# A change to a kernel

A Trainium2 kernel in raw Bass. Each change is traced through the code before it is run; then its result is given, and at the end why.

## The inputs

From the reference program:

~~~python
D_MODEL = 1024
BATCH = 1
SEQ = 256
DEPTH = 1
DEC_BATCH = 8
DEC_SEQ = 4
PAST_LEN = 1024
PAGE_SIZE = 128
SSD_HEADS = 16
SSD_HEAD_DIM = 64
SSD_WIDTH = SSD_HEADS * SSD_HEAD_DIM
SSD_GROUPS = 2
SSD_STATE = 128
SSD_CHUNK = 128
CONV_WIDTH = 4
CONV_CH = SSD_WIDTH + 2 * SSD_GROUPS * SSD_STATE
ATT_HEADS = 8
ATT_HEAD_DIM = 64
ATT_WIDTH = ATT_HEADS * ATT_HEAD_DIM
MOBA_BLOCK = 256
MOBA_TOPK = 3
MOBA_QBLOCK = 32
REL_BUCKETS = 32
REL_MAX_DIST = 128
MIX_WIDTH = SSD_WIDTH + ATT_WIDTH
SPLIT_IDX = [SSD_WIDTH, SSD_WIDTH + CONV_CH, SSD_WIDTH + CONV_CH + SSD_HEADS,
             SSD_WIDTH + CONV_CH + SSD_HEADS + ATT_WIDTH,
             SSD_WIDTH + CONV_CH + SSD_HEADS + 2 * ATT_WIDTH]
IN_PROJ = SSD_WIDTH + CONV_CH + SSD_HEADS + 3 * ATT_WIDTH
MEM_LEN = 256
CA_HEADS = 4
CA_HEAD_DIM = 128
CA_WIDTH = CA_HEADS * CA_HEAD_DIM
FF = 4 * D_MODEL
EPS = 1e-5
kernel_name = 'hymba_ssd_moba_memory_decoder_step'
~~~

The reference program's inputs, by name, type and shape:

~~~text
x_prompt: float32 [1, 256, 1024]
x_sample: float32 [8, 4, 1024]
cache_k: float32 [1, 80, 128, 8, 64]
cache_v: float32 [1, 80, 128, 8, 64]
cache_mem_k: float32 [1, 8, 256, 4, 128]
cache_mem_v: float32 [1, 8, 256, 4, 128]
state_conv: float32 [1, 8, 3, 1536]
state_ssm: float32 [1, 8, 16, 64, 128]
page_table: int32 [8, 8]
mem_prompt: float32 [1, 256, 1024]
norm_mix: float32 [1, 1024]
w_in: float32 [1, 1024, 4112]
conv_w: float32 [1, 4, 1536]
conv_b: float32 [1, 1536]
dt_bias: float32 [1, 16]
a_log: float32 [1, 16]
d_skip: float32 [1, 16]
ssd_norm: float32 [1, 1024]
rel_bias: float32 [32, 8]
w_out: float32 [1, 1536, 1024]
norm_ca: float32 [1, 1024]
norm_mem: float32 [1, 1024]
w_ca_q: float32 [1, 1024, 512]
w_ca_kv: float32 [1, 1024, 1024]
w_ca_o: float32 [1, 512, 1024]
norm_mlp: float32 [1, 1024]
w_up: float32 [1, 1024, 4096]
w_down: float32 [1, 4096, 1024]
norm_final: float32 [1024]
~~~

## The kernel

This version passes the check below. Parts that the changes do not touch are left out, as marked.

~~~python
import math
from contextlib import ExitStack
import numpy as np
import concourse.bass as bass
from concourse import mybir
F32 = mybir.dt.float32
I32 = mybir.dt.int32
ALU = mybir.AluOpType
ACT = mybir.ActivationFunctionType
AX = mybir.AxisListType
ds = bass.ds
P = 128
D = 1024
DT = D // P
NP_ = 256
NB, NI = 8, 4
NS = NB * NI
T = NP_ + NS
H, DH = 8, 64
# ... lines 20 to 26 left out
PAST = 1024
PAGE = 128
NPAGE = PAST // PAGE
BUCKETS, MAXD = 32, 128
EPS = 1e-5
NEG = -1e30
SLOTS = 4
G = 2
GB = NB // G
# ... lines 36 to 51 left out
def constants():
# ... lines 53 to 62 left out
        for key in range(PAST):
# ... lines 64 to 79 left out
    own = np.full((P, G, NS), NEG, f)
    for g in range(G):
        for tok in range(NS):
            own[(g * GB + b4 == tok // NI) & (tok % NI <= i), g, tok] = 0
    c["mask_own"] = own.reshape(P, G * NS)
# ... lines 85 to 87 left out
    c["pair_of"] = (h // 2 == np.arange(DT)[None, :]).astype(f)
    return c
def make_plan():
    seq = []
    def pair(kind, n):
        seq.append(("tile", kind, n, 0))
        seq.append(("tile", kind, n, 1))
    def tile(kind, n, half):
        seq.append(("tile", kind, n, half))
    def unit(*a):
# ... lines 98 to 121 stand in the diff
    unit("K", 1, 1)
    pair("x", 1)
    unit("K", 1, 2)
    pair("x", 2)
    unit("K", 1, 3)
    item("own", 1)
    pair("x", 3)
    item("probs", 0)
    pair("x", 4)
    unit("ST", 0)
    unit("ST", 1)
    pair("x", 5)
# ... lines 134 to 239 left out
    unit("MV", 1)
    item("heads_end", "cross")
    item("pvend", 3)
    for n in range(4):
        pair("cao", n)
    item("ss", "mlp")
    return seq
SEQ = make_plan()
NORM = {"x": 0, "mem": 1, "ssd": 2, "ca": 3, "mlp": 4}
NORMS = list(NORM)
BLOCK, TILE, UNIT, TURN = {}, {}, {}, {}
for s in SEQ:
# ... lines 252 to 254 left out
        TILE[s[1:4]] = len(TILE)
    elif s[0] == "dt":
        TILE["dt"] = len(TILE)
# ... lines 258 to 264 stand in the diff
        EVICT[s[1:4]] = len(EVICT)
    elif s[0] == "dt":
        EVICT["dt"] = len(EVICT)
    elif s[0] == "ss":
        for kind, name in HELD.items():
            if name == s[1]:
                for half in range(2):
# ... lines 272 to 278 stand in the diff
HEAD0 = {"self": 0, "cross": H}
CHUNKS = [2, 0, 1]
PLACE = {q: p for p, q in enumerate(CHUNKS)}
# ... lines 282 to 286 left out
TURN_KEYS, EVICTOR, PLACE_OF = [], {}, {}
def turn(key, engine=None):
    if engine is None:
        engine = "act" if sum(1 for k in TURN_KEYS if k in FREELY) % 2 == 0 else "dve"
        FREELY.add(key)
    TURN[key] = len(TURN)
    EVICTOR[key] = engine
    PLACE_OF[key] = sum(1 for k in TURN_KEYS if EVICTOR[k] == engine) + 1
    TURN_KEYS.append(key)
FREELY = set()
def plan_turns():
    for c in range(DT):
        turn(("x", c))
# ... lines 300 to 312 stand in the diff
            for g in range(*s[1:]):
                turn(("ktok", g)), turn(("vtok", g))
        elif s[0] == "mtok":
            for g in range(2):
                turn(("mktok", g)), turn(("mvtok", g))
        elif s[0] == "own":
            turn(s)
        elif s[0] == "probs":
            turn(("probs", s[1], 0))
            if s[1] < 2:
                turn(("probs", s[1], 1)), turn(("probs", s[1], 2))
        elif s[0] == "pvend":
            turn(("ohead", s[1]))
        elif s[0] == "cv":
            for i in range(3):
                turn(("cvout", i))
        elif s[0] == "tok":
            q = s[1]
            turn(("dtok", q)), turn(("xtok", q, 0)), turn(("xtok", q, 1)), turn(("btok", q))
# ... lines 332 to 381 left out
def build(nc, I, O, scratch):
    ctx = ExitStack()
    with ctx:
        def sb(name, shape, dt=F32):
            return ctx.enter_context(nc.sbuf_tensor(name, shape, dt))
        def sem(name):
            return ctx.enter_context(nc.semaphore(name))
        ps = ctx.enter_context(nc.psum_tensor("ps", [P, 8, 512], F32))
        ident = sb("ident", [P, P])
# ... lines 391 to 397 left out
        pages = sb("pages", [1, NB * NPAGE], I32)
# ... lines 399 to 401 left out
        wring = sb("wring", [P, SLOTS, 2048])
        wdt = sb("wdt", [P, DT, SH])
        big = sb("big", [P, 2 * 4096 + DT * T])
# ... lines 405 to 416 left out
        mkv = sb("mkv", [P, 2048])
        memkT = mkv[:, 0:1024].rearrange("p (c t) -> p c t", c=4)
        memvtok = mkv[:, 1024:2048].rearrange("p (c t) -> p c t", c=2)
        qs = sb("qs", [P, 4, NB, 32])
        sq, acc, rstd = sb("sq", [P, 2, T]), sb("acc", [P, 2, T]), sb("rstd", [P, T])
        rmem = sb("rmem", [P, NP_])
# ... lines 423 to 431 left out
        biasS = tmp[:, 0:PAST + NS]
        xpad_at, ssd_at = PAST + NS, PAST + NS + XT * XPAD
        xpad = tmp[:, xpad_at:ssd_at].rearrange("p (c t) -> p c t", c=XT)
        memw = tmp[:, xpad_at:xpad_at + 2048].rearrange("p (c t) -> p c t", c=DT)
        vTm = tmp[:, xpad_at + 2048:xpad_at + 3072].rearrange("p (c t) -> p c t", c=4)
# ... lines 437 to 443 stand in the diff
        dts_rows = part(4 * T)
        cvin = part(1536)[0:NB * 3, :]
        CS = tmp[:, 0:1024].rearrange("p (s t) -> p s t", s=2)
# ... lines 447 to 482 left out
        dec = sb("dec", [P, DT, NB + 1])
# ... lines 484 to 486 left out
        xKT = part(2 * 1024).rearrange("p (s b t) -> p s b t", s=2, b=GB)
# ... lines 488 to 492 left out
        fnorm = mkv[:, 0:1024]
# ... lines 494 to 497 left out
        parts = xcf[:, 2048:3200].rearrange("p (s u t) -> p s u t", s=2, u=4)
        vtokf = vtok[:, :, :].rearrange("p g n -> p (g n)")
        hw_sums = [vtokf[:, 576 * i:576 * i + 576].rearrange("p (k t) -> p k t", k=4) for i in range(2)]\
# ... lines 501 to 511 stand in the diff
        ssT = [rhs4[:, 1, :], E4[:, 1, :], ssT2, ebuf] + [bbdf[:, 512 * i:512 * i + 512] for i in range(4)]
        own_raw = sb("own_raw", [P, NS])
        def sm(s, a, b):
            return small[:, 24 * s + a:24 * s + b]
        x_in, ident_in, vec_in, const_in = sem("x_in"), sem("ident_in"), sem("vec_in"), sem("const_in")
        mem_in, cv_in, tab_in, pages_in = sem("mem_in"), sem("cv_in"), sem("tab_in"), sem("pages_in")
        dtw_in, fnorm_in = sem("dtw_in"), sem("fnorm_in")
        bias_in = [sem(f"bias_in{i}") for i in range(2)]
        landed = [sem(f"landed{i}") for i in range(SLOTS)]
        kv_in = [sem(f"kv_in{i}") for i in range(2)]
        dense_ps, dense_out = sem("dense_ps"), sem("dense_out")
        chunk_used = sem("chunk_used")
# ... lines 524 to 530 stand in the diff
        v_used, pv_ps, pv_out, heads_out = sem("v_used"), sem("pv_ps"), sem("pv_out"), sem("heads_out")
        dve_step, act_step, pool_step = sem("dve_step"), sem("act_step"), sem("pool_step")
        phase, stores, cv_out, y0_out, sf_out = sem("phase"), sem("stores"), sem("cv_out"), sem("y0_out"), sem("sf_out")
        st_out = [sem(f"st_out{i}") for i in range(G)]
        kst_out = [sem(f"kst_out{i}") for i in range(5)]
        dt_abs, dt_exp, dt_done, alog_exp = sem("dt_abs"), sem("dt_exp"), sem("dt_done"), sem("alog_exp")
        cg_made = sem("cg_made")
        xw_made, rhs_made, mix_made, cs_made = sem("xw_made"), sem("rhs_made"), sem("mix_made"), sem("cs_made")
        y_used, state_made, cz_made = sem("y_used"), sem("state_made"), sem("cz_made")
        bbd_made, ys_made, ssT_used = sem("bbd_made"), sem("ys_made"), sem("ssT_used")
        z_scaled, z_silu = sem("z_scaled"), sem("z_silu")
        p_scores, p_bound, p_exp, p_probs = sem("p_scores"), sem("p_bound"), sem("p_exp"), sem("p_probs")
        ff_done, fin_root, fin_out = sem("ff_done"), sem("fin_root"), sem("fin_out")
        ws_made, hs_made, fs_made, p1_made, relu_done = sem("ws_made"), sem("hs_made"), sem("fs_made"), sem("p1_made"), sem("relu_done")
# ... lines 545 to 551 stand in the diff
                turned(e, TURN_KEYS[u])
        def in_ps(e, key):
            e.wait_ge(turn_ps, TURN[key] + 1)
        def kv_ready(e, unit):
            n = UNIT[unit]
            e.wait_ge(kv_in[n % 2], sum(KV_DMAS[m] * 16 for m in range(n % 2, n + 1, 2)))
# ... lines 558 to 560 left out
        def tile_done(e, key):
            e.wait_ge(dense_out, EVICT[key] + 1)
        def tile_bank_free(e, key):
            if IN_BANK[key]:
                tile_done(e, IN_BANK[key])
        first_slot = N_BLOCKS % SLOTS
        loads_before = [sum(1 for g in range(N_BLOCKS) if g % SLOTS == (first_slot + j) % SLOTS) for j in range(SLOTS)]
# ... lines 568 to 592 left out
        def _(sp):
            def load_block(g):
                key = BLOCKS[g]
                if g >= SLOTS:
                    sp.wait_ge(dense_ps, TILE[BLOCKS[g - SLOTS] + (1,)] + 1)
                k = K_TILES[key[0]]
                sp.dma_start(wring[:, g % SLOTS, 0:k * 256].rearrange("p (k n) -> p k n", k=k),
                             block_source(*key)).then_inc(landed[g % SLOTS], 16)
            def slot_free(n):
# ... lines 602 to 604 left out
                if old[0] in ("K", "MK"):
                    sp.wait_ge(turn_ps, TURN[(old, 3, 1)] + 1)
                elif old[0] in ("V", "MV"):
                    sp.wait_ge(v_used, V_ORDER[old] + 1)
                else:
                    sp.wait_ge(st_out[old[1]], 16 * GB)
            def load_unit(n):
                u = UNITS[n]
                slot_free(n)
# ... lines 614 to 624 stand in the diff
                        sp.dma_start(dst[:, b], cache[u[1] * GB + b].rearrange("(c p) n -> p c n", p=P))\
                            .then_inc(kv_in[n % 2], 16)
                else:
                    for b in range(GB):
# ... lines 629 to 655 stand in the diff
                sp.dma_start(dst[:, :], I[name]).then_inc(const_in, 16)
# ... lines 657 to 669 stand in the diff
                    if g + SLOTS < N_BLOCKS:
                        load_block(g + SLOTS)
                elif s == ("sums", 0):
                    load_unit(UNIT[("V", 0, 0)])
                elif s == ("seg", 0, 1):
                    load_unit(UNIT[("V", 0, 1)])
                elif s[0] == "unit" and s[1] != "ST" and UNIT[s[1:]] + 2 < len(UNITS):
                    load_unit(UNIT[s[1:]] + 2)
            up, down = I["w_up"], I["w_down"]
            def load_up(n):
                s = chunk_slot(n)
                sp.dma_start(wring[:, s, :].rearrange("p (k n) -> p k n", k=DT),
                             up[:, 256 * n:256 * n + 256].rearrange("(k p) n -> p k n", p=P)).then_inc(landed[s], 16)
            def load_down(m, j):
                s = chunk_slot(N_UP + 4 * m + j)
                sp.dma_start(wring[:, s, :].rearrange("p (k n) -> p k n", k=DT),
                             down[1024 * j:1024 * (j + 1), 256 * m:256 * m + 256].rearrange("(k p) n -> p k n", p=P))\
                    .then_inc(landed[s], 16)
            for n in range(N_UP):
                if n < SLOTS:
                    old = BLOCKS[N_BLOCKS - SLOTS + n]
                    sp.wait_ge(dense_ps, TILE[old + (1,)] + 1)
# ... lines 692 to 701 left out
        def _(pool):
# ... lines 703 to 712 left out
            def add_squares(name, n):
                k = NORM[name]
                for c in range(DT):
                    m = 8 * k + c
                    pool.wait_ge(sq_done, m + 1)
                    a = acc[:, k % 2, 0:n]
                    if c == 0:
                        if name == "ssd":
                            in_ps(pool, ("dtok", CHUNKS[2]))
                        elif k >= 2:
                            in_ps(pool, ("ss", NORMS[k - 2]))
                        pool.tensor_copy(a, sq[:, m % 2, 0:n]).then_inc(acc_done, 1)
                    else:
                        pool.wait_ge(acc_done, m)
                        pool.tensor_tensor(a, a, sq[:, m % 2, 0:n], ALU.add).then_inc(acc_done, 1)
# ... lines 728 to 732 left out
            def load_bias(x):
                for q in range(2):
                    pool.dma_start(biasP[:, x % 2, q], bass.AP(scratch.tensor, x * 512 + q * P, [[1, P], [1, 256]]))\
                        .then_inc(bias_in[x % 2], 16)
            def store_states(h):
                src = kvring[:, UNIT[("ST", h)] % 2].rearrange("p b a (c n) -> p b (a c) n", n=SN)
                turned(pool, ("up", 8 * h + 7))
# ... lines 740 to 747 stand in the diff
                    load_bias(0), load_bias(1)
                elif s[0:2] == ("head", "self") and s[2] + 2 < H:
                    pool.wait_ge(p_bound, s[2] + 1)
# ... lines 751 to 762 left out
                elif s[0] == "hist":
                    in_ps(pool, ("mvtok", 1))
# ... lines 765 to 813 left out
                elif s[0] == "meet":
                    pool.wait_ge(stores, n_stores[0])
                    for done in st_out:
                        pool.wait_ge(done, 16 * GB)
# ... lines 818 to 841 left out
        def _(pe):
            def transposes(key, pieces):
# ... lines 844 to 847 left out
                last.then_inc(turn_ps, 1)
            def transposes_in(key, pieces, n):
# ... lines 850 to 852 left out
                last.then_inc(turn_ps, 1)
            def tile(kind, n, half):
                key, slot = (kind, n, half), BLOCK[(kind, n)] % SLOTS
                first = n == 0 and half == 0
                tile_bank_free(pe, key)
                block_ready(pe, (kind, n))
                if kind == "oa" and first:
                    for x in range(H):
                        turned(pe, ("pv", "self", x))
                    pe.wait_ge(heads_out, 2)
                if kind == "cao" and first:
                    for x in range(CROSS):
                        turned(pe, ("pv", "cross", x))
                    pe.wait_ge(scores_used, 4)
                    pe.wait_ge(heads_out, 4)
                for k in range(K_TILES[kind]):
                    if first and kind == "qk":
                        pe.wait_ge(hw_done, k + 1)
                    elif first and kind == "caq":
                        pe.wait_ge(hw_done, 8 + k + 1)
                    elif first and kind == "m":
                        pe.wait_ge(memw_done, k + 1)
                    elif first and kind == "oz":
                        pe.wait_ge(z_scaled, k + 1)
                    if kind == "m":
                        rhs, width = memw[:, k, :], NP_
                    elif kind == "oz":
                        rhs, width = z[:, k, :], T
                    elif kind in ("oa", "cao"):
                        rhs, width = attT[:, k, :], T
                    else:
                        rhs, width = hw[:, k, :], T
                    w = wring[:, slot, k * 256 + half * P:k * 256 + half * P + P]
                    last = pe.matmul(ps[:, BANK[key], 0:width], w, rhs, start=(k == 0), stop=(k == K_TILES[kind] - 1))
                last.then_inc(dense_ps, 1)
            def k_unit(u):
# ... lines 889 to 896 left out
                for c in range(4):
# ... lines 898 to 900 left out
                    turned(pe, (u, c, 0))
                    turned(pe, (u, c, 1))
                    if c == 0 and not cross and u[1:] == (1, 0):
# ... lines 904 to 910 stand in the diff
                    for b in range(GB):
                        last = pe.matmul(ps[32 * b:32 * b + 32, bk, lo:lo + 256], qs[:, c, u[1] * GB + b, :],
                                         (xKT if cross else KT_)[:, step % 2, b, :], start=(c == 0), stop=(c == 3),
                                         tile_position=(0, 32 * b))
                    last.then_inc(kt_used, 1)
            def v_unit(u):
# ... lines 917 to 919 left out
                first = cross or u[2] == 0
                if first and s:
                    pe.wait_ge(pv_out, s)
                if first:
# ... lines 924 to 945 left out
            def head_scores(kind, x):
                if kind == "self":
# ... lines 948 to 952 left out
                    last.then_inc(turn_ps, 1)
# ... lines 954 to 960 left out
            def head_values(kind, x):
# ... lines 962 to 969 left out
                last.then_inc(turn_ps, 1)
# ... lines 971 to 978 left out
            def tokens(q):
# ... lines 980 to 986 left out
                last.then_inc(turn_ps, 1)
# ... lines 988 to 990 left out
            def sums_and_gram(q):
                off, n = TOKS[q]
                lat, upt = (later, upto) if q < 2 else (later_s, upto_s)
                if q == CHUNKS[0]:
                    bank_free(pe, "dec")
                    pe.matmul(ps[:, bank("dec"), 0:72], head_rows[:, :], psums[:, :, :].rearrange("h c b -> h (c b)"),
                              start=True, stop=True).then_inc(turn_ps, 1)
# ... lines 998 to 1003 left out
                pe.matmul(ps[0:n, bank(key), 32:48], upt[0:n, 0:n], dtA, start=True, stop=True).then_inc(turn_ps, 1)
# ... lines 1005 to 1009 left out
                last.then_inc(turn_ps, 1)
            def segments(q, hg):
# ... lines 1012 to 1015 left out
                pe.matmul(ps[0:n, bank(key), :], (later if q < 2 else later_s)[:, :], rhs4[0:n, hg % 2, :],
                          start=True, stop=True).then_inc(turn_ps, 1)
                if q == 1:
                    key = ("acb", hg)
                    bank_free(pe, key)
                    pe.matmul(ps[:, bank(key), :], ones[:, :], rhs4[:, hg % 2, :], start=True, stop=True)\
                        .then_inc(turn_ps, 1)
            def outputs(q, hg):
# ... lines 1024 to 1040 left out
                last.then_inc(turn_ps, 1)
            def chunk_state(q):
                pe.wait_ge(xw_made, PLACE[q] + 1)
                for g in range(2):
                    key = ("st", q, g)
                    bank_free(pe, key)
                    pe.matmul(ps[:, bank(key), :], btok[:, g * P:(g + 1) * P], xwt[:, g * 512:(g + 1) * 512],
                              start=True, stop=True).then_inc(turn_ps, 1)
# ... lines 1049 to 1057 left out
            def update(k):
# ... lines 1059 to 1061 left out
                pe.matmul(ps[:, bank(key), :], xwt[0:NS, c * P:(c + 1) * P], bbd[0:NS, c // 4, GB * bh:GB * bh + GB, :],
                          start=True, stop=True).then_inc(turn_ps, 1)
            def sample_diagonal():
                n = NS
                pe.wait_ge(mix_made, 1)
                for g in range(2):
                    key = ("yd", g)
                    bank_free(pe, key)
                    for j in range(8):
                        h = 8 * g + j
                        last = pe.matmul(ps[0:n, bank(key), j * 64:(j + 1) * 64], E4[0:n, 0, h * n:(h + 1) * n],
                                         xtok[0:n, h * 64:h * 64 + 64], start=True, stop=True)
                    last.then_inc(turn_ps, 1)
            pe.wait_ge(ident_in, 16)
            pe.wait_ge(x_in, 32)
            for c in range(DT):
# ... lines 1078 to 1080 left out
            for s in SEQ:
                if s[0] == "tile":
                    tile(*s[1:])
                elif s[0] == "tab":
# ... lines 1085 to 1099 stand in the diff
                        pe.wait_ge(scores_used, 2)
                        tile_done(pe, ("caq", 1, 1))
                    head_scores(s[1], 0), head_scores(s[1], 1)
# ... lines 1103 to 1108 left out
                elif s == ("ss", "mlp"):
                    continue
                elif s[0] == "ss":
                    k, n = NORM[s[1]], NP_ if s[1] == "mem" else T
                    pe.wait_ge(acc_done, 8 * k + 8)
                    pe.wait_ge(zeros_made, 4)
                    bank_free(pe, s)
                    pe.matmul(ps[:, bank(s), 0:n], ones[:, :], acc[:, k % 2, 0:n], start=True, stop=True)\
                        .then_inc(turn_ps, 1)
# ... lines 1118 to 1150 left out
                elif s[0] == "ys":
# ... lines 1152 to 1156 left out
                    last.then_inc(turn_ps, 1)
# ... lines 1158 to 1171 left out
                elif s[0] == "unit" and s[1] != "ST":
                    (k_unit if s[1] in ("K", "MK") else v_unit)(s[1:])
                elif s[0] in ("kvtok", "mtok"):
                    kv = s[0] == "kvtok"
                    tile_done(pe, ("v", 1, 1) if kv else ("m", 3, 1))
                    for g in range(*(s[1:] if kv else (0, 2))):
                        off, n = TOKS[g]
# ... lines 1179 to 1184 stand in the diff
                            last = pe.matmul(ps[32 * b:32 * b + 32, bank(s), 0:NS], qs[:, c, s[1] * GB + b, :],
                                             kT[:, c, NP_:T], start=(c == 0), stop=(c == 3), tile_position=(0, 32 * b))
                    last.then_inc(turn_ps, 1)
                elif s[0] == "probs":
                    k = s[1]
                    pe.wait_ge(row_exp, k + 1)
                    if k < 2:
# ... lines 1192 to 1194 left out
                        transposes(("probs", k, 2), [(logits[k][:, PAST:PAST + NS], 0)])
# ... lines 1196 to 1210 left out
            for n in range(N_UP):
# ... lines 1212 to 1223 left out
                if n == 0:
# ... lines 1225 to 1227 left out
                    pe.matmul(ps[:, bank(key), 0:T], ones[:, :], acc[:, 0, 0:T], start=True, stop=True).then_inc(turn_ps, 1)
# ... lines 1229 to 1265 left out
        def turn_targets(key):
            kind = key if isinstance(key, str) else key[0]
            b = bank(key)
            if kind == "vec":
# ... lines 1270 to 1277 stand in the diff
            if kind in ("ktok", "mktok"):
                n = TOKS[key[1]][1]
                return (stage[key[1] % 2][0:n, :] if kind == "ktok" else mstage[0:n, key[1], :]), ps[0:n, b, :]
# ... lines 1281 to 1283 left out
            if kind == "own":
# ... lines 1285 to 1358 left out
        def _(act):
# ... lines 1360 to 1364 left out
            def leave(key):
                if EVICTOR[key] != "act":
                    return
                in_ps(act, key)
                if key == "conv":
                    act.wait_ge(zeros_made, 5)
                    hist = ps[:, bank(key), 0:XT * 24].rearrange("p (c b r) -> p c b r", c=XT, b=NB)
                    for b in range(NB):
                        last = act.activation(xpad[:, :, XS + 7 * b:XS + 7 * b + 3], hist[:, :, b, :], ACT.Copy)
                    last.then_inc(turn_act, 1)
                    return
                if key[0] == "ss":
                    n = NP_ if key[1] == "mem" else T
                    if NORM[key[1]]:
                        act.wait_ge(root_done, NORM[key[1]])
                    act.activation(vv[:, 0:n], ps[:, bank(key), 0:n], ACT.Copy, scale=1.0 / D).then_inc(turn_act, 1)
                    return
                target_free(act, key)
                dst, src = turn_targets(key)
                act.activation(dst, src, ACT.Copy).then_inc(turn_act, 1)
            def square(name, c, src, n):
                m = 8 * NORM[name] + c
                if m >= 2:
                    act.wait_ge(acc_done, m - 1)
                act.activation(sq[:, m % 2, 0:n], src, ACT.Square).then_inc(sq_done, 1)
# ... lines 1390 to 1411 left out
            def scan_sums(q):
                n = TOKS[q][1]
                if q == CHUNKS[0]:
# ... lines 1415 to 1417 left out
                    act.activation(dec[:, :, NB:NB + 1], cols[:, :, NB:NB + 1], ACT.Copy).then_inc(turn_act, 1)
# ... lines 1419 to 1422 left out
                act.activation(ex[0:n, :], ps[0:n, bank(("sums", q)), 0:48], ACT.Exp).then_inc(turn_act, 1)
            def segment_exps(q, hg):
# ... lines 1425 to 1429 left out
                act.activation(E4[0:n, k % 2, :], ps[0:n, bank(key), :], ACT.Exp).then_inc(turn_act, 1)
                if q == 1:
# ... lines 1432 to 1437 left out
                    act.activation(CS[:, hg % 2, :], ps[:, bank(key), :], ACT.Exp).then_inc(turn_act, 1)
# ... lines 1439 to 1444 left out
            turned(act, ("x", DT - 1))
            square("x", DT - 1, h3[:, DT - 1, :], T)
            for s in SEQ:
                if s[0] == "unit" and s[1] in ("K", "MK"):
# ... lines 1449 to 1452 left out
                elif s[0] == "ss":
                    leave(s)
                    k, n = NORM[s[1]], NP_ if s[1] == "mem" else T
# ... lines 1456 to 1458 left out
                    act.activation(rmem[:, :] if s[1] == "mem" else rstd[:, 0:n], vv[:, 0:n], ACT.Sqrt, bias=eps_t[:, 0:1])\
                        .then_inc(root_done, 1)
                elif s[0] in ("kvtok", "mtok"):
                    for g in range(*(s[1:] if s[0] == "kvtok" else (0, 2))):
# ... lines 1463 to 1472 stand in the diff
                elif s[0] == "heads_in":
                    head_exps(s[1], 0), head_exps(s[1], 1)
                elif s[0] == "head":
# ... lines 1476 to 1560 left out
        def _(dve):
# ... lines 1562 to 1570 left out
            def leave(key):
                if EVICTOR[key] != "dve":
                    return
                in_ps(dve, key)
                if key == "conv":
                    dve.wait_ge(zeros_made, 5)
                    hist = ps[:, bank(key), 0:XT * 24].rearrange("p (c b r) -> p c b r", c=XT, b=NB)
                    for b in range(NB):
                        last = dve.tensor_copy(xpad[:, :, XS + 7 * b:XS + 7 * b + 3], hist[:, :, b, :])
                    last.then_inc(turn_dve, 1)
                    return
                if key[0] == "ss":
                    n = NP_ if key[1] == "mem" else T
                    if NORM[key[1]]:
                        dve.wait_ge(root_done, NORM[key[1]])
                    dve.tensor_scalar(vv[:, 0:n], ps[:, bank(key), 0:n], 1.0 / D, None, ALU.mult).then_inc(turn_dve, 1)
                    return
                target_free(dve, key)
                dst, src = turn_targets(key)
                dve.tensor_copy(dst, src).then_inc(turn_dve, 1)
            def scale_tile(dst, src, name, c, signal):
                dve.tensor_scalar(dst, src, vec[:, VEC[name] + c:VEC[name] + c + 1], None, ALU.mult).then_inc(signal, 1)
            def tile_out(kind, n, half):
                key, c = (kind, n, half), 2 * n + half
                b, t = BANK[key], EVICT[key]
                dve.wait_ge(dense_ps, TILE[key] + 1)
                rs = rstd
                if kind == "qk" and c < 4:
                    dve.wait_ge(zeros_made, 4)
                    sides = ((0, slice(0, 64)), (1, slice(64, 128)))
                    for side, r in sides:
                        dve.tensor_tensor(qz[r, side, c, :], ps[r, b, 0:NP_], rs[r, 0:NP_], ALU.mult)
                    for side, r in sides:
                        h = 2 * c + side
                        last = dve.tensor_tensor(
                            qs[r, c, :, h * NI:h * NI + NI], ps[r, b, NP_:T].rearrange("p (b i) -> p b i", b=NB),
                            rs[r, NP_:T].rearrange("p (b i) -> p b i", b=NB), ALU.mult)
                    last.then_inc(dense_out, 1)
                elif kind == "qk":
                    dve.tensor_tensor(kT[:, c - 4, :], ps[:, b, 0:T], rs[:, :], ALU.mult).then_inc(dense_out, 1)
# ... lines 1611 to 1616 stand in the diff
                    dve.tensor_tensor(dst, ps[:, b, 0:NP_], rmem[:, :], ALU.mult).then_inc(dense_out, 1)
                elif kind == "x":
                    dve.tensor_tensor(xpad[:, c, CW - 1:XS], ps[:, b, 0:NP_], rs[:, 0:NP_], ALU.mult)
                    dve.tensor_tensor(xpad[:, c, XS:XPAD].rearrange("p (b r) -> p b r", b=NB)[:, :, CW - 1:],
                                      ps[:, b, NP_:T].rearrange("p (b i) -> p b i", b=NB),
                                      rs[:, NP_:T].rearrange("p (b i) -> p b i", b=NB), ALU.mult).then_inc(dense_out, 1)
                    dve.wait_ge(dense_out, t + 1)
                    conv(c)
                elif kind == "caq":
                    if c == 0:
                        dve.wait_ge(qs_clear, 1)
                    dve.tensor_tensor(qz[:, 0, c, :], ps[:, b, 0:NP_], rs[:, 0:NP_], ALU.mult)
                    dve.tensor_tensor(qs[:, c, :, c * NI:c * NI + NI],
                                      ps[:, b, NP_:T].rearrange("p (b i) -> p b i", b=NB),
                                      rs[:, NP_:T].rearrange("p (b i) -> p b i", b=NB), ALU.mult).then_inc(dense_out, 1)
                elif kind == "oz":
                    step(dve.tensor_tensor(zpart, ps[:, b, 0:T], rs[:, :], ALU.mult))
                    dve.tensor_tensor(h3[:, c, :], h3[:, c, :], zpart, ALU.add).then_inc(dense_out, 1)
                    dve.wait_ge(dense_out, t + 1)
                else:
                    dve.tensor_tensor(h3[:, c, :], h3[:, c, :], ps[:, b, 0:T], ALU.add).then_inc(dense_out, 1)
                    dve.wait_ge(dense_out, t + 1)
                    scale_tile(hw[:, c, :], h3[:, c, :], "norm_ca" if kind == "oa" else "norm_mlp", c, hw_done)
            def conv(c):
# ... lines 1641 to 1650 left out
                dve.scalar_tensor_tensor(xc[:, c, NP_:T].rearrange("p (b i) -> p b i", b=NB), xb, w[3], yb,
                                         ALU.mult, ALU.add).then_inc(conv_done, 1)
# ... lines 1653 to 1697 left out
            def dt_in():
                dve.wait_ge(dense_ps, TILE["dt"] + 1)
                dve.tensor_tensor(d[0], ps[0:SH, BANK["dt"], 0:T], rstd[0:SH, :], ALU.mult).then_inc(dense_out, 1)
# ... lines 1701 to 1713 left out
            def dt_rates():
# ... lines 1715 to 1721 left out
                dve.tensor_tensor(psums[:, :, :], spread(sums[:, :], [SH, DT, NB + 1], 1),
                                  spread(pair_of[:, :], [SH, DT, NB + 1], 2), ALU.mult).then_inc(dt_done, 1)
# ... lines 1724 to 1747 left out
            def scan_sums(q):
# ... lines 1749 to 1757 left out
                dve.tensor_tensor(heads(Gm[0:n, :], 2, P)[:, :, 0:n], heads(ps[0:n, bank(key), 0:256], 2, P)[:, :, 0:n],
                                  spread(upt[0:n, 0:n], [n, 2, n], 1), ALU.mult).then_inc(turn_dve, 1)
# ... lines 1760 to 1779 left out
            def gate(q, hg):
# ... lines 1781 to 1790 left out
                last.then_inc(turn_dve, 1)
# ... lines 1792 to 1794 left out
            def sample_result():
# ... lines 1796 to 1806 left out
                dve.tensor_tensor(yo, yo, ysb, ALU.add).then_inc(ys_made, 1)
            def sample_gate():
# ... lines 1809 to 1814 left out
                last.then_inc(turn_dve, 1)
                turned(dve, "ys")
                dve.tensor_tensor(z[:, :, NP_:T], z[:, :, NP_:T], heads(ybuf[:, 0, :], DT, n), ALU.mult)
            def update(k):
# ... lines 1819 to 1828 left out
                last.then_inc(turn_dve, 1)
            def state():
# ... lines 1831 to 1834 left out
                dve.tensor_tensor(st1, st0, st1, ALU.add).then_inc(state_made, 1)
# ... lines 1836 to 1843 left out
            def head_bound(kind, x):
# ... lines 1845 to 1853 left out
                else:
# ... lines 1855 to 1858 left out
                    dve.scalar_tensor_tensor(PL[:, x % 2], sc, DH ** -0.5, biasP[:, x % 2, :, ::-1],
                                             ALU.mult, ALU.add).then_inc(turn_dve, 1)
# ... lines 1861 to 1887 left out
            for c in range(DT):
# ... lines 1889 to 1891 left out
            for c in range(DT):
                turned(dve, ("x", c))
                scale_tile(hw[:, c, :], h3[:, c, :], "norm_mix", c, hw_done)
            for i, s in enumerate(SEQ):
                if s[0] == "tile":
                    if s[1:] == ("cao", 3, 0):
                        weight_sums(0)
                    if s[1:3] not in HELD:
                        tile_out(*s[1:])
                elif s[0] == "tab":
                    dve.wait_ge(tab_in, 16 * 6)
                    dve.tensor_tensor(rbx.rearrange("p (b h i) -> p b h i", b=GB, h=H),
# ... lines 1904 to 1914 stand in the diff
                    turned(dve, "conv")
                elif s[0] == "ss":
                    if s[1] == "mlp":
# ... lines 1918 to 1920 left out
                    for kind, name in HELD.items():
                        if name == s[1]:
                            tile_out(*kind, 0), tile_out(*kind, 1)
                elif s[0] == "unit" and s[1] in ("K", "MK"):
# ... lines 1925 to 1927 left out
                        cross_bounds(s[2])
                elif s[0] in ("kvtok", "mtok"):
                    for g in range(*(s[1:] if s[0] == "kvtok" else (0, 2))):
# ... lines 1931 to 1941 stand in the diff
                elif s[0] == "head":
                    kind, x = s[1:]
                    if x:
# ... lines 1945 to 1954 left out
                elif s[0] == "own":
# ... lines 1956 to 1990 left out
                elif s[0] == "zsq":
                    for c in (2 * s[1], 2 * s[1] + 1):
                        dve.wait_ge(sq_done, 8 * NORM["ssd"] + c + 1)
# ... lines 1994 to 2067 left out
def kernel(**inputs):
# ... lines 2069 to 2076 left out
    scratch = nc.dram_tensor("bias_rows", (H, 512), F32, kind="Internal").ap()
# ... lines 2078 to 2080 left out
~~~

## The check

Each version is built for the chip and then run in the instruction-level simulator with its race detector on. The run must end, and the outputs must be finite and agree with the reference within bounds. A version can fail by a data race, a semaphore race, a deadlock, NaN or inf, wrong values, a read of memory that it has not written, or a refusal by the build. The simulator fills memory that was never written with NaN and refuses most reads of bytes that still belong to an earlier tile.

## Change 1, to the kernel above

~~~diff
--- before.py
+++ after.py
@@ -98,24 +98,30 @@
         seq.append(("unit",) + a)
     def item(*a):
         seq.append(a)
-    item("memt")
+    tile("qk", 0, 0)
+    item("ss", "x")
+    tile("qk", 0, 1)
+    item("memt", 0)
+    tile("qk", 1, 0)
+    item("memt", 1)
+    tile("qk", 1, 1)
+    item("memt", 2)
+    item("memt", 3)
+    unit("K", 0, 0)
+    item("ss", "mem")
+    pair("qk", 2)
     item("tab")
-    pair("qk", 0)
+    unit("K", 0, 1)
     pair("m", 0)
-    item("ss", "x")
-    pair("qk", 1)
-    item("ss", "mem")
+    unit("K", 0, 2)
     pair("m", 1)
-    unit("K", 0, 0)
-    pair("qk", 2)
-    unit("K", 0, 1)
-    pair("m", 2)
-    unit("K", 0, 2)
+    unit("K", 0, 3)
     pair("qk", 3)
-    unit("K", 0, 3)
+    tile("m", 2, 0)
     item("own", 0)
+    tile("m", 2, 1)
+    unit("K", 1, 0)
     pair("m", 3)
-    unit("K", 1, 0)
     item("mtok")
     item("hist")
     pair("x", 0)
@@ -258,7 +264,7 @@
     elif s[0] == "unit":
         UNIT[s[1:]] = len(UNIT)
 N_BLOCKS, N_TILES = len(BLOCK), len(TILE)
-HELD = {("qk", 0): "x", ("m", 0): "mem", ("caq", 0): "ca"}
+HELD = {("qk", 0): "x", ("caq", 0): "ca"}
 EVICT, BANK, IN_BANK = {}, {}, {}
 for s in SEQ:
     if s[0] == "tile" and s[1:3] not in HELD:
@@ -272,7 +278,7 @@
                     EVICT[kind + (half,)] = len(EVICT)
 _last = {}
 for t in TILE:
-    BANK[t] = (4, 5)[t[2]] if t[0:2] == ("m", 0) else sum(1 for k in BANK.values() if k < 2) % 2
+    BANK[t] = len(BANK) % 2
     IN_BANK[t] = _last.get(BANK[t])
     _last[BANK[t]] = t
 N_HEADS = {"self": H, "cross": CROSS}
@@ -300,13 +306,16 @@
     turn("vec")
     for s in SEQ:
         if s[0] == "unit" and s[1] in ("K", "MK"):
+            by = "act" if s[1:] in (("K", 1, 1), ("K", 1, 2), ("K", 1, 3)) else None
             for c in range(4):
-                turn((s[1:], c, 0)), turn((s[1:], c, 1))
+                turn((s[1:], c, 0), by), turn((s[1:], c, 1), by)
         elif s[0] == "ss":
             turn(s)
         elif s[0] == "memt":
-            for c in range(DT):
-                turn(("mem", c))
+            turn(("mem", 2 * s[1]), "both"), turn(("mem", 2 * s[1] + 1), "both")
+        elif s[0] == "tab":
+            for i in range(4):
+                turn(("tab", i), "dve")
         elif s[0] == "hist":
             turn("conv")
         elif s[0] == "kvtok":
@@ -437,7 +446,7 @@
         at[0] = ssd_at
         KT_flat = part(2 * 1024)
         KT_ = KT_flat.rearrange("p (s b t) -> p s b t", s=2, b=GB)
-        memin = KT_flat.rearrange("p (g n) -> p g n", g=2)
+        memin = mkv[:, :].rearrange("p (g n) -> p g n", g=2)
         logit0 = part(PAST + NS)
         mstage = part(1024).rearrange("p (s t) -> p s t", s=2)
         ctmp = part(XPAD)
@@ -501,11 +510,12 @@
             + [kT[:, :, HALF * i:HALF * i + HALF] for i in range(2)]
         assert (DT // 2, HALF) == (4, 144)
         rb_tab = sb("rb_tab", [BUCKETS, H])
-        oh_s = big[:, 0:PAST + NS]
-        oh_p = wring[0:BUCKETS, 3, 0:512]
-        mask_p = wring[0:H, 3, 512:1024]
-        rb_row = wring[0:H, 3, 1024:1536]
-        rbx = wring[:, 3, 1536:1664]
+        zf = big[:, 8192:8192 + DT * T]
+        oh_s = zf[:, 0:PAST + NS]
+        oh_p = zf[0:BUCKETS, 1056:1568]
+        mask_p = zf[0:H, 1568:2080]
+        rb_row = mask_p
+        rbx = zf[:, 2080:2208]
         cg = ebuf[:, 0:XT * 27].rearrange("p (c r) -> p c r", c=XT)
         cvo = st01[0:27, 0:XT * P]
         ysb, yo = CS[0:NS, :, :].rearrange("p s t -> p (s t)"), st01[0:NS, 0:1024]
@@ -524,7 +534,7 @@
         turn_ps, turn_act, turn_dve = sem("turn_ps"), sem("turn_act"), sem("turn_dve")
         sq_done, acc_done, root_done, rstd_done = sem("sq_done"), sem("acc_done"), sem("root_done"), sem("rstd_done")
         hw_done, memw_done, zeros_made, qs_clear = sem("hw_done"), sem("memw_done"), sem("zeros_made"), sem("qs_clear")
-        rbx_made, tab_ps, tab_made, rb_out = sem("rbx_made"), sem("tab_ps"), sem("tab_made"), sem("rb_out")
+        rbx_made, rb_out = sem("rbx_made"), sem("rb_out")
         conv_done, silu_done = sem("conv_done"), sem("silu_done")
         kt_used, scores_used = sem("kt_used"), sem("scores_used")
         bounds_made, row_exp = sem("bounds_made"), sem("row_exp")
@@ -545,7 +555,10 @@
         def bank(key):
             return TURN_BANKS[TURN[key] % len(TURN_BANKS)]
         def turned(e, key):
-            e.wait_ge(turn_dve if EVICTOR[key] == "dve" else turn_act, PLACE_OF[key])
+            if EVICTOR[key] == "both":
+                e.wait_ge(sq_done, 8 * NORM["mem"] + key[1] + 1)
+            else:
+                e.wait_ge(turn_dve if EVICTOR[key] == "dve" else turn_act, PLACE_OF[key])
         def bank_free(e, key):
             u = TURN[key] - len(TURN_BANKS)
             if u >= 0:
@@ -614,11 +627,12 @@
                 dst = kvring[:, n % 2]
                 if u[0] in ("K", "V"):
                     cache = I["cache_k"] if u[0] == "K" else I["cache_v"]
-                    first = (u[1] * 4 + u[2]) * 8
-                    with sp.Fori(0, 8) as i:
-                        page = sp.value_load(pages[0:1, ds(i + first, 1)], min_val=0, max_val=cache.shape[0] - 1)
-                        sp.dma_start(big[:, ds(i * 512 + (n % 2) * 4096, 512)],
-                                     cache[ds(page, 1)].rearrange("o p n -> p (o n)")).then_inc(kv_in[n % 2], 16)
+                    for w in range(2):
+                        with sp.Fori(0, GB) as b:
+                            page = sp.value_load(pages[0:1, ds(b * NPAGE + u[1] * GB * NPAGE + 2 * u[2] + w, 1)],
+                                                 min_val=0, max_val=cache.shape[0] - 1)
+                            sp.dma_start(big[:, ds(b * 1024 + (n % 2) * 4096 + w * 512, 512)],
+                                         cache[ds(page, 1)].rearrange("o p n -> p (o n)")).then_inc(kv_in[n % 2], 16)
                 elif u[0] in ("MK", "MV"):
                     cache = I["cache_mem_k"] if u[0] == "MK" else I["cache_mem_v"]
                     for b in range(GB):
@@ -629,27 +643,28 @@
                         sp.dma_start(dst[:, b].rearrange("p a (c n) -> p (a c) n", n=SN),
                                      I["state_ssm"][u[1] * GB + b].rearrange("(c p) n -> p c n", p=P))\
                             .then_inc(kv_in[n % 2], 16)
+            sp.dma_start(ident[:, :], I["ident"]).then_inc(ident_in, 16)
             sp.dma_start(xin[:, 0:2, :], I["x_prompt"].rearrange("(g p) n -> p g n", p=P)).then_inc(x_in, 16)
             sp.dma_start(xin[0:NS, 2, :], I["x_sample"]).then_inc(x_in, 16)
-            sp.dma_start(ident[:, :], I["ident"]).then_inc(ident_in, 16)
             for name in ("norm_mix", "norm_ca", "norm_mem", "norm_mlp", "ssd_norm", "conv_b", "conv_w"):
                 rows = I[name].rearrange("(r n) -> r n", n=P)
                 sp.dma_start(vec_rows[VEC[name]:VEC[name] + rows.shape[0], :], rows).then_inc(vec_in, 16)
+            load_block(0)
+            sp.dma_start(pages[0:1, :], I["page_table"].rearrange("b w -> (b w)").unsqueeze(0)).then_inc(pages_in, 16)
+            load_block(1)
             sp.dma_start(memin, I["mem_prompt"].rearrange("(g p) n -> p g n", p=P)).then_inc(mem_in, 16)
-            load_block(0)
-            sp.dma_start(cvin, I["state_conv"]).then_inc(cv_in, 16)
-            load_block(1)
+            sp.wait_ge(pages_in, 16)
+            load_unit(0)
+            load_block(2)
             sp.dma_start(rb4[:, :], bass.AP(I["rel_bias"].tensor, 0, [[0, NI], [H, BUCKETS], [1, H]])).then_inc(tab_in, 16)
             sp.dma_start(rb_tab[:, :], I["rel_bias"]).then_inc(tab_in, 16)
             sp.dma_start(step_of[:, :], I["step_of"]).then_inc(tab_in, 16)
             sp.dma_start(oh_s, I["onehot_s"]).then_inc(tab_in, 16)
             sp.dma_start(oh_p, I["onehot_p"]).then_inc(tab_in, 16)
             sp.dma_start(mask_p, I["mask_p"]).then_inc(tab_in, 16)
-            load_block(2)
-            sp.dma_start(pages[0:1, :].rearrange("o (k b w) -> o k b w", k=8, b=GB)[:, 0:4],
-                         I["page_table"][0:GB].rearrange("b (k w) -> k b w", w=2).unsqueeze(0)).then_inc(pages_in, 16)
-            sp.dma_start(pages[0:1, :].rearrange("o (k b w) -> o k b w", k=8, b=GB)[:, 4:8],
-                         I["page_table"][GB:NB].rearrange("b (k w) -> k b w", w=2).unsqueeze(0)).then_inc(pages_in, 16)
+            load_unit(1)
+            load_block(3)
+            sp.dma_start(cvin, I["state_conv"]).then_inc(cv_in, 16)
             for dst, name in ((later, "later"), (upto, "upto"), (later_s, "later_s"), (upto_s, "upto_s"),
                               (batch_of, "batch_of"), (place, "place"), (mask_own, "mask_own"),
                               (head_rows, "head_rows"), (pair_of, "pair_of")):
@@ -657,13 +672,6 @@
             for i, name in enumerate(("dt_bias", "a_log", "d_skip")):
                 sp.dma_start(hcol[:, i:i + 1], I[name].rearrange("(h o) -> h o", o=1)).then_inc(const_in, 16)
             sp.dma_start(wdt[:, :, :], w_in[:, IN_DT:IN_DT + SH].rearrange("(k p) n -> p k n", p=P)).then_inc(dtw_in, 16)
-            sp.wait_ge(tab_made, 3)
-            sp.dma_start(scratch, rb_row).then_inc(rb_out, 16)
-            sp.wait_ge(pages_in, 32)
-            sp.wait_ge(rb_out, 16)
-            load_block(3)
-            load_unit(0)
-            load_unit(1)
             for s in SEQ:
                 if s[0] == "tile" and s[3] == 1:
                     g = BLOCK[s[1:3]]
@@ -740,8 +748,11 @@
                 for b in range(GB):
                     store(O["sample_ssm"][h * GB + b].rearrange("(c p) n -> p c n", p=P), src[:, b], st_out[h])
             for s in SEQ:
-                if s[0] == "memt":
+                if s == ("memt", 0):
                     add_squares("mem", NP_)
+                elif s[0] == "tab":
+                    turned(pool, ("tab", 3))
+                    pool.dma_start(scratch, rb_row).then_inc(rb_out, 16)
                 elif s[0] == "bias":
                     turned(pool, ("up", 15))
                     pool.wait_ge(rb_out, 16)
@@ -904,7 +915,6 @@
                         pe.wait_ge(scores_used, 1)
                     if c == 0 and u == ("K", 0, 0):
                         tile_done(pe, ("qk", 1, 1))
-                        tile_done(pe, ("m", 0, 1))
                     if c == 0 and u == ("MK", 0):
                         tile_done(pe, ("caq", 1, 1))
                     bk, lo = (u[1], 0) if cross else (4 + u[2] // 2, 256 * (u[2] % 2))
@@ -1085,15 +1095,18 @@
                     pe.wait_ge(tab_in, 16 * 6)
                     pe.wait_ge(rbx_made, 1)
                     for i, (a, n) in enumerate(((0, 512), (512, 512), (PAST, NS))):
-                        pe.matmul(ps[:, (4, 5, 7)[i], 0:n], rbx, oh_s[:, a:a + n], start=True, stop=True)
-                    pe.matmul(ps[0:H, 1, :], rb_tab[:, :], oh_p, start=True, stop=True).then_inc(tab_ps, 1)
-                    pe.wait_ge(tab_made, 3)
+                        key = ("tab", i)
+                        bank_free(pe, key)
+                        pe.matmul(ps[:, bank(key), 0:n], rbx, oh_s[:, a:a + n], start=True, stop=True).then_inc(turn_ps, 1)
+                    key = ("tab", 3)
+                    bank_free(pe, key)
+                    pe.matmul(ps[0:H, bank(key), :], rb_tab[:, :], oh_p, start=True, stop=True).then_inc(turn_ps, 1)
                 elif s[0] == "hist":
                     pe.wait_ge(cv_in, 16)
                     transposes("conv", [(cvin[:, c * P:(c + 1) * P], c * 24) for c in range(XT)])
                 elif s[0] == "memt":
                     pe.wait_ge(mem_in, 16)
-                    for c in range(DT):
+                    for c in (2 * s[1], 2 * s[1] + 1):
                         transposes(("mem", c), [(memin[:, g, c * P:(c + 1) * P], g * P) for g in range(2)])
                 elif s[0] == "heads_in":
                     if s[1] == "cross":
@@ -1179,6 +1192,7 @@
                         for name, src in ((("ktok", kT), ("vtok", vT)) if kv else (("mktok", memkT), ("mvtok", vTm))):
                             transposes_in((name, g), [(src[:, c, off:off + n], c * P) for c in range(4)], n)
                 elif s[0] == "own":
+                    tile_done(pe, ("qk", 3, 1))
                     bank_free(pe, s)
                     for b in range(GB):
                         for c in range(4):
@@ -1270,8 +1284,9 @@
                 return vec[:, :], ps[:, b, 0:VROWS]
             if kind == "x":
                 return h3[:, key[1], :], ps[:, b, 0:T]
-            if kind == "mem":
-                return memw[:, key[1], :], ps[:, b, 0:NP_]
+            if kind == "tab":
+                i = key[1]
+                return (biasS[:, 512 * i:512 * i + 512], ps[:, b, :]) if i < 2 else (biasS[:, PAST:], ps[:, b, 0:NS])
             if isinstance(kind, tuple):
                 u, c, w = key
                 return (xKT if u[0] == "MK" else KT_)[:, STEP[(u, c)] % 2, 2 * w:2 * w + 2, :], ps[:, b, :].rearrange("p (b t) -> p b t", b=2)
@@ -1463,10 +1478,9 @@
                         for name in (("ktok", "vtok") if s[0] == "kvtok" else ("mktok", "mvtok")):
                             leave((name, g))
                 elif s[0] == "memt":
-                    for c in range(DT):
-                        leave(("mem", c))
-                        turned(act, ("mem", c))
-                        square("mem", c, memw[:, c, :], NP_)
+                    for c in (2 * s[1], 2 * s[1] + 1):
+                        act.wait_ge(memw_done, c + 1)
+                        square("mem", c, ps[:, bank(("mem", c)), 0:NP_], NP_)
                 elif s[0] == "own":
                     leave(s)
                     row_exps(s[1])
@@ -1611,6 +1625,8 @@
                 elif kind == "v":
                     dve.tensor_tensor(vT[:, c, :], ps[:, b, 0:T], rs[:, :], ALU.mult).then_inc(dense_out, 1)
                 elif kind == "z":
+                    if c == 0:
+                        dve.wait_ge(rb_out, 16)
                     dve.tensor_tensor(z[:, c, :], ps[:, b, 0:T], rs[:, :], ALU.mult).then_inc(dense_out, 1)
                 elif kind == "m":
                     dst = memkT[:, c, :] if c < 4 else vTm[:, c - 4, :]
@@ -1904,11 +1920,11 @@
                                       rb4[:, :].unsqueeze(1).unsqueeze(3).broadcast_to([P, GB, H, NI]),
                                       step_of[:, :].unsqueeze(1).unsqueeze(1).broadcast_to([P, GB, H, NI]), ALU.mult)\
                         .then_inc(rbx_made, 1)
-                    dve.wait_ge(tab_ps, 1)
-                    dve.tensor_copy(biasS[:, 0:PAST].rearrange("p (a n) -> p a n", a=2), ps[:, 4:6, :]).then_inc(tab_made, 1)
-                    dve.tensor_copy(biasS[:, PAST:], ps[:, 7, 0:NS]).then_inc(tab_made, 1)
-                    dve.tensor_tensor(rb_row, ps[0:H, 1, :], mask_p, ALU.add).then_inc(tab_made, 1)
-                    dve.wait_ge(tab_made, 3)
+                    for i in range(3):
+                        leave(("tab", i))
+                    in_ps(dve, ("tab", 3))
+                    dve.tensor_tensor(rb_row, ps[0:H, bank(("tab", 3)), :], mask_p, ALU.add).then_inc(turn_dve, 1)
+                    turned(dve, ("tab", 3))
                 elif s[0] == "hist":
                     leave("conv")
                     dve.wait_ge(zeros_made, 5)
@@ -1931,11 +1947,9 @@
                         for name in (("ktok", "vtok") if s[0] == "kvtok" else ("mktok", "mvtok")):
                             leave((name, g))
                 elif s[0] == "memt":
-                    for c in range(DT):
-                        leave(("mem", c))
-                        turned(dve, ("mem", c))
-                        dve.wait_ge(sq_done, 8 * NORM["mem"] + c + 1)
-                        scale_tile(memw[:, c, :], memw[:, c, :], "norm_mem", c, memw_done)
+                    for c in (2 * s[1], 2 * s[1] + 1):
+                        in_ps(dve, ("mem", c))
+                        scale_tile(memw[:, c, :], ps[:, bank(("mem", c)), 0:NP_], "norm_mem", c, memw_done)
                 elif s[0] == "heads_in":
                     head_bound(s[1], 0), head_bound(s[1], 1)
                     head_norm(s[1], 0)
~~~

### Trace

1. The hunks in order.
- make_plan: "memt" becomes four items; qk 0 is split around `item("ss", "x")`; K 0 0 precedes "ss mem"; tab follows qk 2; own 0 stands between the halves of m 2.
- `HELD` loses m 0; `BANK[t] = len(BANK) % 2` puts every tile in banks 0 and 1.
- plan_turns: "mem" turns get evictor "both"; four "tab" turns go to dve; K 1 1 to K 1 3 go to act.
- `memin` moves to mkv; the table inputs move to `zf = big[:, 8192:...]`; rb_row aliases mask_p.
- Semaphores tab_ps and tab_made go; `turned` gains a "both" branch.
- Page loads become two loops over b; pages is one linear load; early SP loads are reordered.
- Pool issues the scratch store. PE drops a wait on m 0, allocates tab banks by turn, and waits for qk 3 1 at own.
- ACT and DVE read mem from PSUM directly; z waits rb_out.

2. Tile numbering. TILE order is (qk,0,0)=0, (qk,0,1)=1, (qk,1,0)=2. Does splitting qk 0 around its own "ss" break EVICT? At ("ss","x") the HELD loop gives EVICT 0 and 1 to both halves; the later tile entry is skipped by `s[1:3] not in HELD`. DVE at "ss x" runs both tile_outs. The second waits `dense_ps >= 2`, which PE reaches after the ss matmul. PE's (qk,0,1) uses bank 1, whose IN_BANK is None, so it needs nothing from DVE. There is no cycle. (qk,1,0) takes bank 0 and waits EVICT 0. Closed.

3. Tile m 0 now evicts at its own place. DVE uses rmem in `ps[:, b, 0:NP_], rmem[:, :]`. "ss mem" precedes pair m 0 in SEQ on every engine. The reciprocal on rmem is in lines left out, but the old code ran the m 0 eviction inside the same "ss" branch after it, so the normalisation stands before the HELD loop. The PE wait `memw_done, k + 1` for the first m tile remains. The banks 4 and 5 it used are now free of m and tab, so dropping `tile_done(pe, ("m", 0, 1))` before K 0 0 loses no order. qs for c=0..3 comes from qk 0 and 1, still guarded by tile_done(qk,1,1).

4. The mem turns with "both". DVE does `in_ps(dve, ("mem", c))` and scales PSUM into memw with memw_done. ACT does `act.wait_ge(memw_done, c + 1)` and squares the same bank. Could the two engines collide in one PSUM bank? The Trainium skill's PSUM page makes even read against read in one bank and quadrant an error. ACT starts only after DVE's increment on completion, so the reads are serial. The next user of that bank waits `sq_done >= 8 + c + 1`. For c=0 that is 9: eight x squares plus the first mem square. For c=7 it is 16. Each value implies the DVE read through memw_done. Closed by ACT's wait.

5. sq slots. Mem square c has m = 8 + c and waits acc_done >= m - 1: 7 for c=0, 14 for c=7. Pool runs all eight at ("memt", 0), waiting sq_done 9 to 16. Pool's acc is index 1. Pool stays there until ACT reaches memt 3, and ACT reaches it with "ss x" and memt 0 to 2 ahead. PE's memt needs mem_in and bank_free on earlier turns. No cycle.

6. Turn order and places. TURN follows SEQ: x 0..7, vec, ss x, mem 0..7, K 0 0, ss mem, tab. PLACE_OF counts keys of the same evictor; "both" keys count in neither turn_act nor turn_dve, and neither engine increments those for mem. The tab turns increment turn_dve three times by leave and once by the explicit add: places match. Parity for freely assigned keys: 8 mem and 24 K turns are removed, both even, so ss x stays dve and ss mem act. For K 1 1 to K 1 3 both engines call leave, and the EVICTOR test selects act.

7. Tab data. zf has 8 * 288 = 2304 words. oh_s ends at 1056, oh_p at 1568, mask_p at 2080, rbx at 2208: it fits. rb_row overwrites mask_p in place with equal shape [8,512], one elementwise add with a PSUM and an SBUF input, both from partition 0. Pool waits `turned(pool, ("tab", 3))` before the store. Could the z eviction overwrite rb_row during that DMA? `if c == 0: dve.wait_ge(rb_out, 16)` closes it; oh_s and rbx were read by PE matmuls DVE waited for by in_ps. A DVE consumer of biasS is ordered by `turned(dve, ("tab", 3))`, the last of four same-engine increments. The removed tab_made waits were on PE, SP and DVE; PE's banks are now covered by bank_free.

8. Does target_free handle ("tab", i)? Its body is left out. turn_targets returns for "tab" before the tuple test, with widths 512, 512 and 32 matching the PSUM writes. biasS at tmp[0:1056] has CS as a later alias, so nothing needs freeing.

9. Pages. Old index i = 2b + w wrote at i*512 = b*1024 + w*512, from order (k b w). New: w=0, b=0 for K 0 0 reads entry 0; b=3, w=1 of unit (1,3) reads 24 + 32 + 6 + 1 = 63, the last of 64. Destinations agree: slot 1, b=3, w=1 starts at 7680 and ends at 8192. There are 8 increments of 16 as before. SP waits pages_in 16 before the first value_load.

10. Early loads. load_unit(0) and (1) write big[0:8192] at once; the old resident there, oh_s, has moved. Block 3 goes into wring slot 3, whose table tenants have moved. Where xin lives is in lines left out: it cannot lie in big[0:1056], since oh_s was loaded there without a wait, but kvring's rest cannot be excluded. No printed line shows an overlap.

11. memin in mkv[0:2048]. memkT's first write is m 0's eviction, after matmuls that waited memw_done 8, so after all transposes of memin. KT_ no longer overlaps memin.

12. SP order against PE. tile(qk,0,1) loads block 4 (m 1) after TILE 1; unit K 0 0 loads K 0 2 after its last transposes; K 1 0 loads K 1 2. PE's K 0 0 needs unit 0, loaded in the preamble; K 1 0 needs unit 4, loaded at K 0 2. Each of these SP waits is on PE work whose inputs were issued earlier. Closed.

13. own 0. It reads kT[:, 0..3, 256:288], written by qk 2 and qk 3. The wait tile_done(qk,3,1) covers them. DVE evicts qk 3 before own, and PE's m 2 0 waits its bank predecessor and block_ready. K 1 0's wait on scores_used follows DVE's own 0, whose inputs PE has already issued. Closed.

14. Weighing. No fault follows from the printed lines. The riskiest new access is the two-engine read of the mem banks, closed by `act.wait_ge(memw_done, c + 1)` and the sq_done branch of turned; next is z over the tables, closed by the rb_out wait. The residue is hidden aliases of xin and target_free. The forecast is a pass.

Verdict before the run: it passes the check (chance of passing: 77 in 100).

### Result

The version passed the check. It also gave the right result on a Trainium2 chip.

## Why change 1 passed

A near version failed with a data race:

~~~text
PsumBankConflict: PSUM bank conflict (core 0): DVE READ(ps) and the earlier Activation READ(ps) both use PSUM bank 3, partitions 0-31, and nothing orders them: the earlier instruction is Activation instruction #15 and engine DVE is only synchronized with Activation instructions through #14.
Prior Instruction I-5148 : ACT Activation wait:S[acc_done]>=7 out=[dt.float32@sq_set:[[576, 128], [1, 256]]] in=[dt.float32@ps_set+1536:[[4096, 128], [1, 256]], 0, 1, 0] func=ActivationFunctionType.Square  update:S[sq_done]++1
[cut]
~~~

From that version to this one:

~~~diff
--- before.py
+++ after.py
@@ -118,6 +118,7 @@
     unit("K", 0, 3)
     pair("qk", 3)
+    tile("m", 2, 0)
     item("own", 0)
-    pair("m", 2)
+    tile("m", 2, 1)
     unit("K", 1, 0)
     pair("m", 3)
@@ -557,5 +558,4 @@
             if EVICTOR[key] == "both":
                 e.wait_ge(sq_done, 8 * NORM["mem"] + key[1] + 1)
-                e.wait_ge(memw_done, key[1] + 1)
             else:
                 e.wait_ge(turn_dve if EVICTOR[key] == "dve" else turn_act, PLACE_OF[key])
@@ -1193,4 +1193,5 @@
                             transposes_in((name, g), [(src[:, c, off:off + n], c * P) for c in range(4)], n)
                 elif s[0] == "own":
+                    tile_done(pe, ("qk", 3, 1))
                     bank_free(pe, s)
                     for b in range(GB):
@@ -1479,5 +1480,5 @@
                 elif s[0] == "memt":
                     for c in (2 * s[1], 2 * s[1] + 1):
-                        in_ps(act, ("mem", c))
+                        act.wait_ge(memw_done, c + 1)
                         square("mem", c, ps[:, bank(("mem", c)), 0:NP_], NP_)
                 elif s[0] == "own":
~~~

The easiest place to break is the PSUM bank of each mem transpose, which two engines now read. DVE does `in_ps(dve, ("mem", c))` and scales the bank into memw, signalling memw_done. ACT squares the same bank. The code decides the case: `act.wait_ge(memw_done, c + 1)` starts ACT only after DVE's completed read. Reuse then needs one wait: `8 * NORM["mem"] + key[1] + 1` squares, 9 for c=0 and 16 for c=7, each implying the DVE read.

The near version had `in_ps(act, ("mem", c))` there. For that bank both engines waited only for PE (ACT's acc_done wait guards its sq slot), and the extra `e.wait_ge(memw_done, key[1] + 1)` in `turned` guarded reuse, not the two reads. Its message names a DVE read and an ACT Square read of bank 3, unordered. I-5148 waits `S[acc_done]>=7`, so m = 8 and c = 0, and its offset 1536 over 512 is bank 3.

The Trainium skill's PSUM page counts read against read in one bank and quadrant as a collision, as the message does. The passing version also gave the right result on the chip.

The trace in hindsight. The forecast was right. Step 4 decided it, closing the two reads by ACT's wait on memw_done. Recounted: waits 9 and 16, acc_done 7 and 14, 24 K turns, zf end 2208 of 2304, page index 63, last page load into words 7680 to 8192. Steps resting on left-out lines or a guess include 3 (the rmem normalisation, and which banks TURN_BANKS holds), 6 (that both engines call leave for the K units), 7 (that z lies over the tables), 8 (target_free), 10 (where xin lives), 13 (where scores_used is raised). The pass settles these for this version in the simulator, and no overlap of xin with the early loads was reported.

To carry over. When a change lets two engines read a PSUM bank directly instead of through a copy in SBUF, check that one engine's read waits for the other's completion, since two reads of one bank and quadrant already collide. A wait that only guards the bank's reuse does not order them.
